# A change to a kernel

A Trainium2 kernel in raw Bass. Each change is traced through the code before it is run; then its result is given, and at the end why.

## The inputs

From the reference program:

~~~python
D_MODEL = 1024
BATCH = 1
SEQ = 256
DEPTH = 2
GRID_W = 64
CTX_LEN = 256
N_MIXERS = 2
EPS = 1e-6
N_MOD = 6
M_HEADS = 8
M_DK = 64
M_DV = 128
M_CHUNK = 64
M_CONV = 3
M_F_BIAS = 3.5
H_HEADS = 8
H_DK = 128
H_DV = 128
H_CHUNK = 32
FFN_HIDDEN = 2816
N_EXPERTS = 8
TOP_K = 2
EXPERT_HIDDEN = 2816
F32 = jnp.float32
kernel_name = 'hybrid_mlstm_hgrn2_moe_dit'
_drawn_inputs = setup_inputs
def setup_inputs(seed: int = 0) -> dict:
    key = jax.random.key(seed)
    keys = jax.random.split(key, 24)
    D = D_MODEL
    n_even = (DEPTH + 1) // 2
    n_odd = DEPTH // 2
    m_in = 2 * M_HEADS * M_DK + 2 * M_HEADS * M_DV + 4 * M_HEADS
    h_in = 3 * H_HEADS * H_DK + 2 * H_HEADS * H_DV
    def nrm(k, shape, scale):
        return jax.random.normal(k, shape, jnp.float32) * scale
    gate_offset = jnp.tile(jnp.array([0.0, M_F_BIAS, 0.0, M_F_BIAS], jnp.float32)[:, None], (1, M_HEADS))
    return {
        'x': nrm(keys[0], (BATCH, SEQ, D), 1.0),
        'c': nrm(keys[1], (BATCH, D), 1.0),
        'ctx': nrm(keys[2], (BATCH, CTX_LEN, D), 1.0),
        'c_ctx': nrm(keys[3], (D,), 1.0),
        'mod_w': nrm(keys[4], (DEPTH, D, N_MOD * D), 0.5 * D ** -0.5),
        'mod_b': nrm(keys[5], (DEPTH, N_MOD * D), 0.02),
        'norm_g': 1.0 + nrm(keys[6], (DEPTH, 4, D), 0.1),
        'm_w_in': nrm(keys[7], (n_even, D, m_in), D ** -0.5),
        'm_b_gate': gate_offset + nrm(keys[8], (n_even, 4, M_HEADS), 0.5),
        'm_w_conv': nrm(keys[9], (n_even, M_CONV, 2 * M_HEADS * M_DK), M_CONV ** -0.5),
        'm_g_head': 1.0 + nrm(keys[10], (n_even, M_HEADS * M_DV), 0.1),
        'm_w_out': nrm(keys[11], (n_even, M_HEADS * M_DV, D), (M_HEADS * M_DV) ** -0.5),
        'h_w_in': nrm(keys[12], (n_odd, D, h_in), D ** -0.5),
        'h_b_f': nrm(keys[13], (n_odd, 2, H_HEADS * H_DK), 0.1),
        'h_lb_raw': nrm(keys[14], (n_odd, 2, H_HEADS * H_DK), 1.0),
        'h_g_head': 1.0 + nrm(keys[15], (n_odd, H_HEADS * H_DV), 0.1),
        'h_w_out': nrm(keys[16], (n_odd, H_HEADS * H_DV, D), (H_HEADS * H_DV) ** -0.5),
        'f_w_gu': nrm(keys[17], (n_even, D, 2 * FFN_HIDDEN), D ** -0.5),
        'f_w_down': nrm(keys[18], (n_even, FFN_HIDDEN, D), FFN_HIDDEN ** -0.5),
        'e_w_router': nrm(keys[19], (n_odd, D, N_EXPERTS), D ** -0.5),
        'e_b_router': nrm(keys[20], (n_odd, N_EXPERTS), 0.01),
        'e_w_gu': nrm(keys[21], (n_odd, N_EXPERTS, D, 2 * EXPERT_HIDDEN), D ** -0.5),
        'e_w_down': nrm(keys[22], (n_odd, N_EXPERTS, EXPERT_HIDDEN, D), EXPERT_HIDDEN ** -0.5),
    }
def setup_inputs(seed=0):
    import zlib
    import numpy as np
    out = dict(_drawn_inputs(seed))
    spreads = {}
    factors = {'h_b_f': 2.876, 'e_b_router': 8.0}
    for name, (base, spread) in spreads.items():
        noise = np.random.default_rng([zlib.crc32(name.encode()), seed]).standard_normal(out[name].shape)
        drawn = base * np.exp(spread * noise) if base else spread * noise
        out[name] = jnp.asarray(drawn.astype(out[name].dtype))
    for name, factor in factors.items():
        out[name] = (out[name] * factor).astype(out[name].dtype)
    return out
~~~

## The kernel

This version passes the check below. Parts that the changes do not touch are left out, as marked.

~~~python
from contextlib import ExitStack
import concourse.bass as bass
from concourse import mybir
from concourse.alu_op_type import AluOpType as ALU
F32 = mybir.dt.float32
F32R = mybir.dt.float32r
I32 = mybir.dt.int32
U8 = mybir.dt.uint8
ACT = mybir.ActivationFunctionType
AX = mybir.AxisListType
P = 128
D = 1024
KD = D // P
CTX, LAT = 256, 256
T = CTX + LAT
NT = T // P
HALF = 512
EPS = 1e-6
N_MOD = 6
HEADS = 8
DV = 128
M_DK = 64
# ... lines 23 to 34 left out
RING = 2
SLOT = KD * HALF
# ... lines 37 to 41 left out
E_UP_UNITS = tuple((pair, side, sum(E_CHUNKS[pair][:u]), m)
# ... lines 43 to 55 left out
        self.engine, self.sem, self.n = engine, sem, 0
# ... lines 57 to 106 left out
    for first in range(0, FC, F_GROUP):
# ... lines 108 to 118 left out
    for first in (D, 0, 4 * D):
# ... lines 120 to 125 left out
class Background:
# ... lines 127 to 202 left out
    def take(self, dve, q, n, bank):
# ... lines 204 to 206 left out
        if self.is_gate(q):
# ... lines 208 to 210 left out
            self.nc.vector.tensor_tensor(gate, gate, k.ps[:, bank, :], ALU.mult).then_inc(self.taken, 1)
        else:
            j0, j1 = streams[0], streams[-1] + 1
            self.nc.vector.tensor_copy(k.mod_cols[:, m, :, j0:j1],
                                       k.ps[:, bank, 0:2 * KD].rearrange("p (c j) -> p c j", j=2)[:, :, j0:j1]).then_inc(self.taken, 1)
# ... lines 216 to 219 left out
class SideVector:
# ... lines 221 to 238 left out
    def multiply(self, act, n):
# ... lines 240 to 244 left out
        self.nc.scalar.activation(self.product, self.slots[c % 2], ACT.Copy, scale=self.k.c_cols[:, c, j:j + 1]).then_inc(self.scaled, 1)
# ... lines 246 to 261 left out
    def take(self, dve, bank):
        dve.wait_ge(self.summed, 1)
        self.nc.vector.tensor_copy(self.k.mod_cols[:, self.m, :, :],
                                   self.k.ps[:, bank, 0:2 * KD].rearrange("p (c j) -> p c j", j=2)).then_inc(self.taken, 1)
# ... lines 266 to 272 left out
def opening(k):
# ... lines 274 to 285 left out
    rows = k.ex[0:2, 2 * D:3 * D].rearrange("p (b n) -> p b n", b=2)
    staged = [x.rearrange("p (c n) -> p c n", c=KD) for x in k.first_units]
    with nc.Block() as block:
# ... lines 289 to 305 left out
        def _(pool):
# ... lines 307 to 314 left out
            pool.iota(iota_i[:, 0:384], pattern=[[1, 384]], base=0, channel_multiplier=0).then_inc(iota_made, 1)
            pool.iota(iota_i[:, 384:400], pattern=[[0, 2], [1, 8]], base=8, channel_multiplier=0).then_inc(iota_made, 1)
# ... lines 317 to 327 left out
        def _(act):
# ... lines 329 to 344 left out
            def copy_row(n):
# ... lines 346 to 348 left out
                nc.scalar.activation(rows[0:2, n % 2, :], k.ps[0:2, 2 + n % 2, :], ACT.Copy).then_inc(row_copied, 1)
# ... lines 350 to 416 left out
        def _(dve):
# ... lines 418 to 424 left out
            nc.vector.tensor_tensor(k.lb_exp[:, :], k.lb_raw[:, :], k.lb_raw[:, :], ALU.subtract).then_inc(lb_ready, 1)
# ... lines 426 to 473 left out
def norm_in(k, name, which, tiles, column_major=False, u_cols=None):
# ... lines 475 to 478 left out
    t0, t1 = tiles[0], tiles[-1] + 1
# ... lines 480 to 487 left out
    with nc.Block() as block:
# ... lines 489 to 503 left out
        def _(dve):
            dve.wait_ge(root, 1)
            nc.vector.reciprocal(k.rstd[:, t0:t1], k.rms[:, t0:t1]).then_inc(recip, 1)
# ... lines 507 to 524 left out
def residual_scalar(k, act, r, tiles, copies, summed=None):
    nc = k.nc
    if copies:
        for n, i in enumerate(tiles):
            act.wait_ge(r.ready, r.ready_value(i, 0))
            nc.scalar.activation(k.tok[:, i, 0:HALF], k.ps[:, r.bank(i, 0), :], ACT.Copy).then_inc(r.copied_a, 1)
# ... lines 531 to 540 left out
def residual_vector(k, dve, r, tiles, which, copies):
    nc = k.nc
    if copies:
        for n, i in enumerate(tiles):
            dve.wait_ge(r.ready, r.ready_value(i, 1))
            nc.vector.tensor_copy(k.tok[:, i, HALF:D], k.ps[:, r.bank(i, 1), :]).then_inc(r.copied_b, 1)
# ... lines 547 to 553 left out
def residual_sems(k, name, bank, ready_value):
    r = Names()
    r.bank, r.ready_value = bank, ready_value
# ... lines 557 to 559 left out
class TileTail:
    def __init__(self, k, name, gate, norm, banks, u, column_major, t0=0):
# ... lines 562 to 565 left out
        self.links, self.t0 = 0, t0
# ... lines 567 to 574 left out
    def squares_of_resid(self, act, i):
        k = self.k
        act.wait_ge(self.added, i - self.t0 + 1)
        self.nc.scalar.activation(k.tok[:, i, :], k.resid[:, i, :], ACT.Square, accum_out=k.ssq2[:, i:i + 1]).then_inc(self.squared2, 1)
        act.wait_ge(self.squared2, i - self.t0 + 1)
        self.nc.scalar.activation(k.rms2[:, i:i + 1], k.ssq2[:, i:i + 1], ACT.Sqrt, bias=k.eps[:, 0:1], scale=1.0 / D).then_inc(self.root2, 1)
    def normalize(self, act, i):
        k = self.k
        act.wait_ge(self.recip2, i - self.t0 + 1)
        self.nc.scalar.activation(k.tok[:, i, :], k.resid[:, i, :], ACT.Copy, scale=k.rstd2[:, i:i + 1]).then_inc(self.normed, 1)
    def into_resid(self, dve, i, parts):
        k, nc = self.k, self.nc
        dve.wait_ge(self.root, i - self.t0 + 1)
# ... lines 588 to 597 left out
    def reciprocal(self, dve, i):
        k = self.k
        dve.wait_ge(self.root2, i - self.t0 + 1)
        self.nc.vector.reciprocal(k.rstd2[:, i:i + 1], k.rms2[:, i:i + 1]).then_inc(self.recip2, 1)
    def turn(self, pe, i):
        k = self.k
        pe.wait_ge(self.normed, i - self.t0 + 1)
# ... lines 605 to 614 left out
    def shifted_by_scalar(self, act, j):
        k = self.k
        act.wait_ge(self.turned, 2 * j + 2 - self.t0)
# ... lines 618 to 621 left out
    def shifted_by_vector(self, dve, j):
        k = self.k
        dve.wait_ge(self.turned, 2 * j + 2 - self.t0)
# ... lines 625 to 628 left out
class Pieces:
    def __init__(self, k, name, u0, kinds, jobs, ready, high, low, u_raw=None, late=None, order=None, behind=None):
        self.nc, self.s, self.u0, self.kinds, self.jobs, self.ready = k.nc, k.stream, u0, kinds, jobs, ready
        self.high, self.low, self.u_raw = high, low, u_raw
# ... lines 633 to 648 left out
    def parts(self, p):
        high, low = self.late[p] if p in self.late else (self.high[p % 2], self.low[p % 2])
# ... lines 651 to 655 left out
    def split_high(self, act, p):
# ... lines 657 to 662 left out
        self.nc.scalar.activation(self.parts(p)[0], self.raw(p), ACT.Copy).then_inc(self.high_done, 1)
    def split_low(self, dve, p):
# ... lines 665 to 667 left out
        high, low = self.parts(p)
        self.nc.vector.tensor_tensor(low, self.raw(p), high.bitcast(F32), ALU.subtract).then_inc(self.low_done, 1)
    def split_u_high(self, act):
        for c in range(KD):
            self.nc.scalar.activation(self.k.u_high[:, c, :], self.u_raw[:, c, :], ACT.Copy).then_inc(self.u_high_done, 1)
            if c in (1, 3):
                self.split_high(act, c // 2)
    def split_u_low(self, dve):
        for c in range(KD):
            dve.wait_ge(self.u_high_done, c + 1)
            self.nc.vector.tensor_tensor(self.k.u_low[:, c, :], self.u_raw[:, c, :], self.k.u_high[:, c, :].bitcast(F32),
                                         ALU.subtract).then_inc(self.u_low_done, 1)
            if c in (1, 3):
                self.split_low(dve, c // 2)
def mlstm_in(k):
# ... lines 683 to 696 left out
    with nc.Block() as block:
# ... lines 698 to 717 left out
        def _(pe):
# ... lines 719 to 758 left out
            for r in range(24):
# ... lines 760 to 768 left out
                if r == 18:
                    for n, bank in enumerate((5, 6, 7, 0)):
                        bg.sum(pe, 0, n, bank, 0)
# ... lines 772 to 774 left out
                if r == 20:
                    pe.wait_ge(scan_ready, 1)
                    for q, src in enumerate((k.scan_a, k.scan_a_rev, k.scan_e, k.scan_e_rev)):
# ... lines 778 to 782 left out
        def _(act):
# ... lines 784 to 790 left out
            def copy(r):
                if r < 8:
                    act.wait_ge(conv_done, r + 1)
                    nc.scalar.activation(k.qk[:, r, :], pre[:, (r % 2) * HALF:(r % 2 + 1) * HALF], ACT.Silu).then_inc(job_copied, 1)
                elif r < 16:
                    i, half = r % 4, (r - 8) // 4
                    act.wait_ge(job_ready, r + 1)
                    nc.scalar.activation(k.vaug[:, i, 4 * half:4 * half + 4, 0:DV],
                                         k.ps[:, 1 + r % 4, :].rearrange("p (h d) -> p h d", h=4), ACT.Copy).then_inc(job_copied, 1)
# ... lines 800 to 830 left out
        def _(dve):
# ... lines 832 to 840 left out
            def scan_sums():
# ... lines 842 to 844 left out
                chain.link(nc.vector.scalar_tensor_tensor(out=t, in0=z, scalar=0.0, in1=t, op0=ALU.min, op1=ALU.subtract))
                chain.link(nc.vector.tensor_tensor_scan(z, t, k.zeros[0:16, :], 0.0, ALU.add, ALU.add))
                chain.link(nc.vector.scalar_tensor_tensor(out=i_sum, in0=k.ps[0:16, 6, :], scalar=k.gate_bias[0:16, 0:1],
                                                          in1=z, op0=ALU.add, op1=ALU.subtract))
# ... lines 849 to 879 left out
            for r in range(18, 24):
                w.split_low(dve, r + 2)
                if r == 18:
                    for n, bank in enumerate((5, 6, 7, 0)):
                        bg.take(dve, 0, n, bank)
# ... lines 885 to 891 left out
SEEN = {0: [(0, 4), (1, 4), (2, 4), (3, 4)], 1: [(0, 4), (0, 4), (2, 3), (2, 4)]}
SOURCES = {0: [[0], [0, 1], [0, 1, 2], [0, 1, 2, 3]], 1: [[0, 1], [1], [0, 1, 2, 3], [0, 1, 3]]}
def head_sums(k, first, end):
    return k.head_sum.rearrange("p (i h) -> p i h", h=HEADS)[:, :, first:end]
def scale_heads(k, engine, n, i, first, end):
    heads = k.tok[:, i, first * DV:end * DV].rearrange("p (h c) -> p h c", c=DV)
    scales = k.head_sum[:, n * HEADS + first:n * HEADS + end].unsqueeze(2).to_broadcast([P, end - first, DV])
# ... lines 899 to 903 left out
def mlstm_heads(k):
    nc = k.nc
    scored, spread, weighed, probs = k.sem("a_scored"), k.sem("a_spread"), k.sem("a_weighed"), k.sem("a_probs")
# ... lines 907 to 909 left out
    decay = k.ex[:, 0:4 * HALF].rearrange("p (s t) -> p s t", s=NT)
    part = k.ex[:, 4 * HALF:6 * HALF].rearrange("p (b t) -> p b t", b=2)
    turns = 2 * HEADS
    V_STEP, V_FIRST = 171, (5 * HALF, 6 * HALF + 345)
    flat_ps = k.ps.rearrange("p b n -> p (b n)")
    def value_of(d, i):
        at = V_FIRST[d] + i * V_STEP
        return flat_ps[:, at:at + DV + 1]
    def values_of(d, first, n):
        own = value_of(d, 0)
# ... lines 920 to 925 stand in the diff
        def _(sp):
# ... lines 927 to 936 stand in the diff
                for j in range(NT):
                    bank, col = score_cols(j)
                    t0 = 0 if j < 2 else 256
                    last = nc.tensor.matmul(k.ps[:, bank, col + t0:col + T], k.qk[base:base + 64, 4 + h // 2, j * P:(j + 1) * P],
                                            k.qk[base:base + 64, h // 2, t0:T], start=True, stop=True)
                last.then_inc(scored, 1)
            def spread_m(n):
                h, d = n // 2, n % 2
                if n >= 2:
# ... lines 946 to 951 left out
            def values(n):
# ... lines 953 to 956 left out
                for i in (0, 1, 2, 3) if d == 0 else (1, 2, 3, 0):
# ... lines 958 to 960 left out
                    for m, j in enumerate(js):
# ... lines 962 to 974 left out
                    values(n - 1)
            values(turns - 1)
        @block.scalar
        def _(act):
            def squares_of(h):
                act.wait_ge(added, h + 1)
                if h >= 2:
                    act.wait_ge(squares, NT * (h - 1))
                for i in range(NT):
# ... lines 984 to 989 stand in the diff
                nc.scalar.activation(k.m_high[0:16, d, :], src[0:16, :], ACT.Copy).then_inc(m_split, 1)
            for n in range(turns):
                h, d = n // 2, n % 2
                if n >= 5 and n % 2:
                    squares_of((n - 5) // 2)
                act.wait_ge(spread, n + 1)
                for j in range(NT):
                    t0, t1 = (x * P for x in SEEN[d][j])
                    if n:
# ... lines 999 to 1004 stand in the diff
            nc.scalar.activation(sums, sums, ACT.Sqrt, bias=k.eps[:, 0:1], scale=1.0 / DV).then_inc(rooted, 1)
        @block.vector
        def _(dve):
            chain = Chain(dve, own)
            for d, src in enumerate((k.scan_m, k.scan_m_rev)):
                dve.wait_ge(m_split, 2 * d + 2)
                nc.vector.tensor_tensor(k.m_low[0:16, d, :], src[0:16, :], k.m_high[0:16, d, :].bitcast(F32), ALU.subtract).then_inc(m_split, 1)
            def weigh(n):
                h, d = n // 2, n % 2
                dve.wait_ge(scored, h + 1)
                if n >= 2:
                    dve.wait_ge(turn_done, n - 1)
                for j in range(NT):
                    t0, t1 = (x * P for x in SEEN[d][j])
                    bank, col = score_cols(j)
                    dve.wait_ge(weighed, 4 * n + j + 1)
                    nc.vector.scalar_tensor_tensor(out=prob[:, n % 2, j, t0:t1], in0=k.ps[:, bank, col + t0:col + t1],
                                                   scalar=SHIFT, in1=decay[:, j, t0:t1], op0=ALU.mult,
                                                   op1=ALU.mult).then_inc(probs, 1)
            def finish(n):
                h, d = n // 2, n % 2
                dve.wait_ge(turn_done, n + 1)
                out_den, out_values = values_of(d, DV, 1).rearrange("p i c -> p (i c)"), values_of(d, 0, DV)
                den = k.den[:, n % 2, :]
                chain.link(nc.vector.tensor_tensor(den, out_den, k.e_cols[:, :, 8 * d + h], ALU.max))
                chain.link(nc.vector.scalar_tensor_tensor(out=den, in0=out_den, scalar=-1.0, in1=den,
                                                          op0=ALU.mult, op1=ALU.max))
                chain.link(nc.vector.reciprocal(den, den))
                if n >= 2:
# ... lines 1034 to 1043 stand in the diff
            chain.link(nc.vector.reciprocal(sums, sums))
            scale_all(k, nc.vector, 0, 4)
        @block.gpsimd
        def _(pool):
            def add(h):
                pool.wait_ge(summed, 2 * h + 2)
                hv = k.tok[:, :, h * DV:(h + 1) * DV]
                pool.tensor_tensor(hv, part[:, 0, :].rearrange("p (i c) -> p i c", i=NT),
                                   part[:, 1, :].rearrange("p (i c) -> p i c", i=NT), ALU.add).then_inc(added, 1)
            pool.memset(k.zero_rows, 0.0).then_inc(zeros_made, 1)
            for n in range(turns):
                d = n % 2
                pool.wait_ge(probs, 4 * n + 4)
                flat = k.u_area[:, d * NT * T:(d + 1) * NT * T]
                diag = bass.AP(flat.tensor, flat.offset, [list(flat.ap[0]), [T + P, NT], [1, P]])
                sign = 1 if d == 0 else -1
                pool.affine_select(out=diag, in_=diag, compare_op=ALU.is_ge, fill=0.0, base=0,
# ... lines 1061 to 1063 left out
            add(HEADS - 1)
def mixer_out(k, name, unit, tiles, gain0, gate_of, column_major, heads_scaled, u_next, vector=None):
    nc, s, u0 = k.nc, k.stream, k.plan[unit]
    n_t = len(tiles)
    t0 = tiles[0]
# ... lines 1069 to 1071 left out
    tail = TileTail(k, name + "_tail", 0, 1, k.ps.rearrange("p (b j t) n -> p j b t n", b=2, j=2), u_next, False, t0)
    late = {4 + q: tuple(k.late_rows[:, n * W_PIECE:(n + 1) * W_PIECE] for n in (2 * q, 2 * q + 1)) for q in range(2)}
    bg, scaled = k.bg, k.sem(name + "_scaled")
    w = Pieces(k, name, u0, ["rows"] * 2, [range(n_t), range(n_t, 2 * n_t)], first_half, k.out_parts[:2], k.out_parts[2:], late=late,
               order={4: 2, 5: 3, 6: 0, 7: 1}, behind={6: 2, 7: 3})
    width = n_t * P
    col0 = t0 * P
    sums_of = lambda n: k.head_sum[:, n * HEADS + 4:(n + 1) * HEADS]
    split_behind = (0, 2, 5, 7)
    h_cols = k.big[:, 0:KD * T].rearrange("p (c t) -> p c t", c=KD)
    with nc.Block() as block:
# ... lines 1083 to 1096 left out
        def _(act):
            if heads_scaled:
                h = HEADS - 1
                for i in tiles:
                    nc.scalar.activation(k.junk[:, i * DV:(i + 1) * DV], k.tok[:, i, h * DV:(h + 1) * DV], ACT.Square,
                                         accum_out=k.head_sum[:, i * HEADS + h:i * HEADS + h + 1]).then_inc(squared, 1)
                act.wait_ge(squared, n_t)
                sums = head_sums(k, h, HEADS)
                nc.scalar.activation(sums, sums, ACT.Sqrt, bias=k.eps[:, 0:1], scale=1.0 / DV).then_inc(rooted, 1)
            else:
                for n, i in enumerate(tiles):
# ... lines 1108 to 1111 left out
            for h in range(HEADS):
                act.wait_ge(cols_copied, h + 1)
                nc.scalar.activation(k.u_high[:, h, col0:col0 + width], h_cols[:, h, col0:col0 + width], ACT.Copy).then_inc(w.u_high_done, 1)
# ... lines 1115 to 1118 left out
            for n, i in enumerate(tiles):
# ... lines 1120 to 1124 left out
            rest = k.ssq_b[:, t0:t0 + n_t]
            nc.scalar.activation(rest, rest, ACT.Identity, bias=k.eps[:, 0:1], scale=1.0 / D).then_inc(rest_ready, 1)
            act.wait_ge(rest_ready, 1)
            def squares_of_y(i):
                n = i - t0
# ... lines 1130 to 1135 left out
            squares_of_y(t0)
# ... lines 1137 to 1148 left out
        def _(dve):
            def low(h):
                dve.wait_ge(w.u_high_done, h + 1)
                cols = slice(col0, col0 + width)
                nc.vector.tensor_tensor(k.u_low[:, h, cols], h_cols[:, h, cols], k.u_high[:, h, cols].bitcast(F32),
                                        ALU.subtract).then_inc(w.u_low_done, 1)
            def last_head():
                dve.wait_ge(rooted, 1)
                sums = head_sums(k, HEADS - 1, HEADS)
                nc.vector.reciprocal(sums, sums).then_inc(own, 1)
                dve.wait_ge(own, 1)
                heads = k.tok[:, :, (HEADS - 1) * DV:HEADS * DV]
                nc.vector.tensor_tensor(heads, heads, sums.to_broadcast([P, NT, DV]), ALU.mult).then_inc(normed, 1)
            if not heads_scaled:
                for n in range(n_t):
                    dve.wait_ge(squared, n + 1)
                    nc.vector.tensor_reduce(out=sums_of(n), in_=k.sq[:, n, 0:HALF].rearrange("p (h c) -> p h c", h=HEADS // 2),
                                            op=ALU.add, axis=AX.X).then_inc(own, 1)
            def later_heads():
                for n, i in enumerate(tiles):
# ... lines 1169 to 1171 left out
                    scale_heads(k, nc.vector, n, i, HEADS // 2, HEADS).then_inc(normed, 1)
            for h in range(HEADS):
# ... lines 1174 to 1181 left out
                if h:
                    low(h - 1)
# ... lines 1184 to 1189 left out
                elif heads_scaled and h == 2:
                    scale_all(k, nc.vector, 4, HEADS - 1).then_inc(normed, 1)
                if vector and h in (3, 5):
                    bg.item(dve, vector * KD + h // 2 - 1)
            low(HEADS - 1)
# ... lines 1195 to 1216 left out
        def _(pe):
# ... lines 1218 to 1228 left out
            def products(p, i):
                half, q = p // 4, w.quarter(p)
                wh, wl = w.parts(p)
                for m in range(2):
                    c, first, final = 2 * q + m, p % 4 == 0 and m == 0, p % 4 == 3 and m == 1
                    pe.wait_ge(w.u_low_done, HEADS if half else c + 1)
# ... lines 1235 to 1263 left out
def feed_forward(k):
# ... lines 1265 to 1311 left out
    with nc.Block() as block:
# ... lines 1313 to 1326 left out
        def _(pe):
            pe.nop().then_inc(used, W_BUFS)
            def group(g, c):
                for p in range(2 * c):
                    q, side = p // 2, p % 2
                    bank = 2 * (q % 3) + side
                    if q < 3:
                        pe.wait_ge(y_added, g * 8 + (bank + 1))
# ... lines 1335 to 1401 left out
        def _(act):
            def split(g, c, p):
# ... lines 1404 to 1407 left out
                nc.scalar.activation(piece(k.fw_high, g, c, p), raw(c, p), ACT.Copy).then_inc(high_done, 1)
            def post(g, c, p):
# ... lines 1410 to 1414 left out
                elif 0 < p <= 2 * c and p % 2 == 0:
                    q -= 1
                    act.wait_ge(mult_done, g * F_GROUP + (2 + q + 1))
                    nc.scalar.activation(k.fh_high[:, q, :], hid_raw[:, q % 2, :], ACT.Copy).then_inc(hid_high, 1)
            for m in range(KD):
                nc.scalar.activation(k.u_high[:, m, :], k.u_raw[:, m, :], ACT.Copy).then_inc(u_high, 1)
# ... lines 1421 to 1445 left out
        def _(dve):
            dve.nop().then_inc(y_added, 8)
            dve.nop().then_inc(mult_done, 2)
            def split(g, c, p):
                dve.wait_ge(high_done, g * per + (p + 1))
                nc.vector.tensor_tensor(piece(k.fw_low, g, c, p), raw(c, p), piece(k.fw_high, g, c, p).bitcast(F32), ALU.subtract).then_inc(low_done, 1)
            def post(g, c, p):
# ... lines 1453 to 1457 left out
                elif 0 < p <= 2 * c and p % 2 == 0:
                    q -= 1
                    dve.wait_ge(hid_high, g * F_GROUP + (q + 1))
                    nc.vector.tensor_tensor(k.fh_low[:, q, :], hid_raw[:, q % 2, :], k.fh_high[:, q, :].bitcast(F32),
                                            ALU.subtract).then_inc(hid_low, 1)
# ... lines 1463 to 1483 left out
            for m in range(KD):
                dve.wait_ge(u_high, m + 1)
                nc.vector.tensor_tensor(k.u_low[:, m, :], k.u_raw[:, m, :], k.u_high[:, m, :].bitcast(F32), ALU.subtract).then_inc(u_low, 1)
# ... lines 1487 to 1505 left out
def hgrn_in(k):
# ... lines 1507 to 1532 left out
    with nc.Block() as block:
# ... lines 1534 to 1546 left out
        def _(pe):
            for p in range(4 * units):
# ... lines 1549 to 1558 left out
                for n in (jobs_of[u] if w.by_rows(p) else jobs_after(p)):
                    _, kind, i = jobs[n]
                    rows = kind in ("f_row", "v")
# ... lines 1562 to 1586 left out
        def _(act):
            def take(n):
                u, kind, i = jobs[n]
# ... lines 1590 to 1595 left out
                elif kind == "f_col":
                    c = (u % 2) * 4 + i
                    col = (u // 2) * KD + c
                    nc.scalar.activation(k.f_cols[:, u // 2, c, :], k.ps[:, n % BANKS, 0:LAT], ACT.Sigmoid,
                                         bias=k.vcol[:, 104 + col:105 + col]).then_inc(copied_a, 1)
# ... lines 1601 to 1615 left out
        def _(pool):
            pool.memset(bg.bias_rows[7], 0.0).then_inc(bg.cleared, 1)
            pool.wait_ge(lb_in, 32)
            pool.tensor_tensor(lb, lb, lb, ALU.subtract).then_inc(lb_row, 1)
        @block.vector
        def _(dve):
            chain = Chain(dve, own)
            def take(n):
                u, kind, i = jobs[n]
# ... lines 1625 to 1633 left out
                elif kind == "f_col":
                    dve.wait_ge(*freed(n))
                    c = (u % 2) * 4 + i
                    col = (u // 2) * KD + c
# ... lines 1638 to 1672 left out
def hgrn_pairs(k):
# ... lines 1674 to 1698 left out
    with nc.Block() as block:
        @block.tensor
        def _(pe):
# ... lines 1702 to 1725 left out
            for level in range(-1, LEVELS + 1):
                for g in range(2):
# ... lines 1728 to 1743 left out
                    for i in range(2):
                        bank = bank_of(n, i)
# ... lines 1746 to 1771 left out
        def _(dve):
# ... lines 1773 to 1776 left out
            def take(level, g):
                n = (level + 1) * 2 + g
                for i in range(2):
                    bank = bank_of(n, i)
# ... lines 1781 to 1829 left out
        def _(act):
# ... lines 1831 to 1834 left out
            def keep_state(m):
                act.wait_ge(stated, m + 1)
                nc.scalar.activation(k.state[:, 4 * m:4 * m + 4, :], k.ps[:, 6 + m % 2, :].rearrange("p (h c) -> p h c", h=4),
                                     ACT.Copy).then_inc(copied, 1)
# ... lines 1839 to 1871 left out
            for g in range(2):
                n = (LEVELS + 1) * 2 + g
                for i in range(2):
                    act.wait_ge(paired, 2 * n + i + 1)
                    nc.scalar.activation(k.pair_cross[:, g, i, :, :], k.ps[:, bank_of(n, i), :].rearrange("p (h t) -> p h t", h=G),
                                         ACT.Copy).then_inc(cross_taken, 1)
# ... lines 1878 to 1942 left out
def routing(k):
# ... lines 1944 to 1947 left out
    L, EQ, CAND, OH1, OH2, L2, _, SEL = (r[:, n, :, :] for n in range(8))
    V1, V2, IDX, W1, W2, EX = (r[:, 8 + n // 4, :, 2 * (n % 4):2 * (n % 4) + 1] for n in range(6))
    per = lambda v: v.to_broadcast([P, 2, EXPERTS])
    with nc.Block() as block:
# ... lines 1952 to 1966 left out
        def _(act):
            for i in range(2):
                nc.scalar.activation(k.tok_high[:, i, :], k.tok[:, 2 + i, :], ACT.Copy).then_inc(parts, 1)
            act.wait_ge(k.e_loaded[0], 16)
            for p in range(2):
                nc.scalar.activation(piece(k.w_high, p), raw_piece(k, p), ACT.Copy).then_inc(k.e_high_done, 1)
# ... lines 1973 to 1975 left out
            nc.scalar.activation(piece(k.w_high, 2), raw_piece(k, 2), ACT.Copy).then_inc(k.e_high_done, 1)
        @block.vector
        def _(dve):
# ... lines 1979 to 1983 left out
            nc.vector.tensor_tensor(piece(k.w_low, 0), raw_piece(k, 0), piece(k.w_high, 0).bitcast(F32),
                                    ALU.subtract).then_inc(k.e_low_done, 1)
# ... lines 1986 to 1998 left out
            nc.vector.tensor_tensor(EX, V2, V1, ALU.subtract).then_inc(diff, 1)
# ... lines 2000 to 2019 left out
    (_, m), n, b = chunks_of(p % (2 * E_UNITS)), width_of(p % (2 * E_UNITS)), p % E_BUFS
# ... lines 2021 to 2023 left out
    (_, m), n, b, j = chunks_of(p), width_of(p), p % 2, p // 2
    slot = k.e_ring[:, (j % E_RING) * E_SLOT:(j % E_RING + 1) * E_SLOT]
    return slot[:, 0:2 * m * n].rearrange("p (c n) -> p c n", c=m)[:, :, b * n:(b + 1) * n]
def load_expert_unit(k, sp, e, j):
    slot = k.e_ring[:, (j % E_RING) * E_SLOT:(j % E_RING + 1) * E_SLOT]
    if j < len(E_UP_UNITS):
        pair, side, c, m = E_UP_UNITS[j]
        first, n = E_COLS[2 * pair][0], 2 * E_COLS[2 * pair][1]
# ... lines 2032 to 2036 left out
def experts(k):
# ... lines 2038 to 2062 left out
    def tile_of(p):
        if p >= Y0:
            return None
        pair, side, c, m = E_UP_UNITS[p // 2]
        return (2 * pair + p % 2, side) if c + m == KD else None
    def rows_of_tile(t):
        first, n = E_COLS[t]
# ... lines 2070 to 2076 left out
    with nc.Block() as block:
# ... lines 2078 to 2167 left out
        def _(pe):
# ... lines 2169 to 2217 left out
            def one_expert(it, final):
# ... lines 2219 to 2230 left out
                for p in range(Y0):
                    pair, side, c, m = E_UP_UNITS[p // 2]
                    b = p % 2
                    if c == 0:
                        pe.wait_ge(S.hid_done if side else S.silu_ready, it * TILES + 2 * pair + b + 1)
# ... lines 2236 to 2255 left out
        def _(act):
            def split(it, p):
# ... lines 2258 to 2261 left out
                nc.scalar.activation(piece(k.w_high, p), raw_piece(k, p), ACT.Copy).then_inc(S.high_done, 1)
            def first_list_rows():
                act.wait_ge(S.gathered, 1)
                for half in range(2):
                    nc.scalar.activation(k.list_rows[:, half * HALF:(half + 1) * HALF], k.ps[:, 4 + half, :], ACT.Copy).then_inc(S.rows_copied, 1)
# ... lines 2267 to 2272 left out
            def list_high(m):
                act.wait_ge(S.list_made, m + 1)
                act.wait_ge(S.list_made_a, m + 1)
                nc.scalar.activation(k.list_h, k.list_raw, ACT.Copy).then_inc(S.list_high, 1)
# ... lines 2277 to 2281 left out
            def keep_y(it, half):
# ... lines 2283 to 2285 left out
                nc.scalar.activation(k.y_rows[:, half * HALF:(half + 1) * HALF], k.ps[:, 4 + half, :], ACT.Copy).then_inc(S.y_kept, 1)
# ... lines 2287 to 2290 left out
            def y_high(it, half):
                act.wait_ge(S.used, it * PIECES + (E_BUFS + PIECES - 1 + half))
                nc.scalar.activation(k.ey_high[:, half * HALF:(half + 1) * HALF], k.ps[:, 4 + half, :], ACT.Copy).then_inc(S.y_high, 1)
            def one_expert(it, final):
                for p in range(PIECES):
# ... lines 2296 to 2301 left out
                    if p - 1 in HIDDEN_TURNS:
# ... lines 2303 to 2305 left out
                        nc.scalar.activation(k.hid_h[:, first:first + m, :],
                                             k.ps[:, 7 - t % 2, 0:m * P].rearrange("p (f t) -> p f t", f=m), ACT.Copy).then_inc(S.hid_high, 1)
                    if p == 9 and final:
                        act.wait_ge(S.pturned, 1)
                        nc.scalar.activation(k.place_cols[:, :], k.ps[:, 6, 0:256], ACT.Copy).then_inc(S.pcopied, 1)
# ... lines 2311 to 2335 left out
        def _(dve):
# ... lines 2337 to 2339 left out
            def split(it, p):
                dve.wait_ge(S.high_done, it * PIECES + (p + 1))
                nc.vector.tensor_tensor(piece(k.w_low, p), raw_piece(k, p), piece(k.w_high, p).bitcast(F32), ALU.subtract).then_inc(S.low_done, 1)
# ... lines 2343 to 2352 left out
            def list_low(m):
                dve.wait_ge(S.list_high, m + 1)
                nc.vector.tensor_tensor(k.list_l, k.list_raw, k.list_h.bitcast(F32), ALU.subtract).then_inc(S.list_low, 1)
# ... lines 2356 to 2372 left out
            def one_expert(it, final):
                for p in range(PIECES):
# ... lines 2375 to 2382 left out
                    if p - 1 in HIDDEN_TURNS:
# ... lines 2384 to 2386 left out
                        nc.vector.tensor_tensor(k.hid_l[:, first:first + m, :],
                                                k.ps[:, 7 - t % 2, 0:m * P].rearrange("p (f t) -> p f t", f=m),
                                                k.hid_h[:, first:first + m, :].bitcast(F32), ALU.subtract).then_inc(S.hid_low, 1)
# ... lines 2390 to 2402 left out
            def y_low(half):
                dve.wait_ge(S.y_high, half + 1)
                cols = slice(half * HALF, (half + 1) * HALF)
                nc.vector.tensor_tensor(k.ey_low[:, cols], k.ps[:, 4 + half, :], k.ey_high[:, cols].bitcast(F32), ALU.subtract).then_inc(S.y_low, 1)
# ... lines 2407 to 2420 left out
            for i in range(2):
# ... lines 2422 to 2424 left out
                for half in range(2):
                    cols = slice(half * HALF, (half + 1) * HALF)
# ... lines 2427 to 2429 left out
def hybrid_mlstm_hgrn2_moe(nc, a, out, stages=99):
    with ExitStack() as stack:
        def sb(name, shape, dtype=F32):
            return stack.enter_context(nc.sbuf_tensor(name, shape, dtype))
        stage_sems = []
        def sem(name):
            stage_sems.append(nc.alloc_semaphore(name))
            return stage_sems[-1]
        k = Names()
        k.nc, k.a, k.out, k.sem = nc, a, out, sem
        resid_at = -(-nc.sbuf_base // 32) * 32
# ... lines 2441 to 2446 left out
        k.ones, k.ident, k.before, k.after = (sb(n, [P, P]) for n in ("ones", "ident", "before", "after"))
# ... lines 2448 to 2467 left out
        k.head_sum = sb("head_sum", [P, NT * HEADS])
        base = -(-nc.sbuf_base // 64) * 64
        def at(name, words, first, dtype=F32):
            return nc.alloc_sbuf_tensor_at(name, [P, words], dtype, offset=base + 4 * first)[:, :]
        chunked = lambda area: area.rearrange("p (c t) -> p c t", c=KD)
        k.u_area = at("u_area", KD * T, 0)
        k.u_cols = k.u_area.rearrange("p (c t) -> p c t", c=KD)
        k.u_high, k.u_low = chunked(at("u_high", KD * T, 0, F32R)), chunked(at("u_low", KD * T, KD * T, F32R))
        k.ring = at("ring", RING * SLOT, 2 * KD * T)
        bg_at = 2 * KD * T + RING * SLOT
        bg_area = at("bg_area", 4 * D, bg_at)
        k.bg_ring = bg_area[:, 0:2 * D]
        big_words = 2 * KD * T + NT * HEADS * VST
        big_at = bg_at + 4 * D
        k.big = at("big", big_words, big_at)
        k.u_raw = chunked(k.big[:, KD * T:2 * KD * T])
        parts = W_BUFS * W_PIECE
        k.fh_high, k.fh_low = (at(n, F_GROUP * T, big_at + m * F_GROUP * T, F32R).rearrange("p (f t) -> p f t", f=F_GROUP)
                               for m, n in enumerate(("fh_high", "fh_low")))
        k.fd_high, k.fd_low = (at(n, 4 * D, m * 4 * D, F32R).rearrange("p (f n) -> p f n", f=4) for m, n in enumerate(("fd_high", "fd_low")))
        k.u_turned = chunked(k.ex)
        k.fw_high = at("fw_high", parts, big_at + 2 * F_GROUP * T, F32R)
        k.fw_low = at("fw_low", parts, big_at + 2 * F_GROUP * T + parts, F32R)
        k.qk = k.big[:, 0:KD * T].rearrange("p (c t) -> p c t", c=KD)
        k.o_cols = k.big[:, KD * T:2 * KD * T].rearrange("p (c t) -> p c t", c=KD)
        k.vaug = k.big[:, 2 * KD * T:big_words].rearrange("p (i h c) -> p i h c", i=NT, h=HEADS)
        k.sq = k.big[:, 2 * KD * T:2 * KD * T + NT * D].rearrange("p (i n) -> p i n", i=NT)
        k.late_rows = at("late_rows", 4 * D, big_at + 2 * KD * T, F32R)
# ... lines 2496 to 2503 left out
        k.joined = at("joined", KD * LAT, KD * T).rearrange("p (c t) -> p c t", c=KD)
# ... lines 2505 to 2507 left out
        k.m_high, k.m_low = (at(n, 2 * T, KD * T + m * 2 * T, F32R).rearrange("p (d t) -> p d t", d=2) for m, n in enumerate(("m_high", "m_low")))
        k.m_pick = at("m_pick", 16, KD * T + 4 * T, F32R)
        k.zero_rows = at("zero_rows", D, KD * T + 4 * T + 64)
        k.lists = nc.dram_tensor("expert_rows", [LIST_BLOCKS, P, D], F32, kind="Internal").ap()
# ... lines 2512 to 2525 left out
        k.ps = stack.enter_context(nc.psum_tensor("ps", [P, 8, HALF], F32))
        k.x_in = stack.enter_context(nc.semaphore("x_in"))
        k.stream = WeightStream(k.ring, [stack.enter_context(nc.semaphore(f"loaded{i}")) for i in range(RING)])
        plan_stream(k)
        k.q_fac = k.stream.slot(k.plan["h_out"] + 1).rearrange("p (d c t) -> p d c t", d=2, c=KD)
        k.first_units = [k.u_area, at("first_unit1", KD * T, KD * T), bg_area, k.big[:, 0:KD * T]]
        k.bg = Background(k, lambda name: stack.enter_context(nc.semaphore(name)))
        near, far = ({j: bg_area[:, (2 + j) * D:(3 + j) * D] for j in range(2)}, {j: k.ex[:, (2 + j) * D:(3 + j) * D] for j in range(2)})
        k.bg.acc = {q: far if q in (3, 5) else {1: near[0]} if q >= 6 else near for q in range(9)}
        k.bias_zero = k.gate[:, 1, 0, :]
        k.bg.bias_rows = {q: k.bias_zero if q < 2 else k.junk if q < 7 else near[1] for q in range(9)}
        words = 4 * NT * D
        resid_first, tok_first, ex_first, junk_first = ((resid_at - base + n * words) // 4 for n in (0, 1, 3, 4))
        spare = big_at + big_words
        m_parts = [at(f"m_part{n}", W_PIECE, first, F32R) for n, first in
                   enumerate((tok_first + HALF, tok_first + HALF + D, tok_first + HALF + 2 * D, spare))]
        h_parts = [at(f"h_part{n}", W_PIECE, first, F32R) for n, first in
# ... lines 2543 to 2548 stand in the diff
            k.tok_high = at("tok_high", 2 * D, first_word + 2 * NT * D, F32R).rearrange("p (i n) -> p i n", i=2)
            k.tok_low = at("tok_low", 2 * D, first_word + NT * D, F32R).rearrange("p (i n) -> p i n", i=2)
        def place_ring():
            assert E_RING * E_SLOT == RING * SLOT + 4 * D
            k.e_ring = at("e_ring", E_RING * E_SLOT, 2 * KD * T)
            k.e_loaded = [sem(f"e_loaded{i}") for i in range(E_RING)]
        def place_experts():
            for first, end, group in ((0, 2 * KD * T, (("w_high3", E_PIECE, F32R), ("e_hid", 2 * HALF, F32), ("hid_h", FC * P, F32R),
                                                       ("list_h", KD * P, F32R), ("list_l", KD * P, F32R))),
# ... lines 2558 to 2563 left out
                                      (ex_first, ex_first + HALF, (("places", 2 * P, F32R), ("place_cols", 2 * P, F32R)))):
                for name, words, dtype in group:
                    area[name] = at(name, words, first, dtype)
                    first += words
# ... lines 2568 to 2588 left out
        for n, stage in enumerate(order[:stages]):
# ... lines 2590 to 2598 left out
def kernel(**inputs):
# ... lines 2600 to 2604 left out
    for name in _INS:
        array = _np.ascontiguousarray(inputs[name])
        arrays[f"in_{name}_dram"] = array
        args[name] = nc.dram_tensor(f"in_{name}_dram", array.shape, mybir.dt.from_np(array.dtype), kind="ExternalInput").ap()
    out = nc.dram_tensor("out_0_dram", inputs["x"].shape, F32, kind="ExternalOutput").ap()
# ... lines 2610 to 2612 left out
~~~

## The check

Each version is built for the chip and then run in the instruction-level simulator with its race detector on. The run must end, and the outputs must be finite and agree with the reference within bounds. A version can fail by a data race, a semaphore race, a deadlock, NaN or inf, wrong values, a read of memory that it has not written, or a refusal by the build. The simulator fills memory that was never written with NaN and refuses most reads of bytes that still belong to an earlier tile.

## Change 1, to the kernel above

~~~diff
--- before.py
+++ after.py
@@ -920,6 +920,12 @@
         return bass.AP(own.tensor, own.offset + first, [list(own.ap[0]), [V_STEP, NT], [1, n]])
     def score_cols(j):
         return (j, 0) if j < 2 else (2, (j - 2) * 256 - 256)
+    split_q, split_k, low_q, low_k = k.sem("a_split_q"), k.sem("a_split_k"), k.sem("a_low_q"), k.sem("a_low_k")
+    twice_in = [k.sem(f"a_twice_in{n}") for n in range(2)]
+    PAIRS = HEADS // 2
+    own_rows, other_rows = (slice(0, M_DK), slice(M_DK, P)), (slice(M_DK, P), slice(0, M_DK))
+    stacks = lambda pair, kind, odd: k.stacks[(pair - 1) % 2][kind][odd]
+    words = lambda pair, kind, odd: k.stack_words[(pair - 1) % 2][kind][odd]
     zeros_made, lists_zeroed = k.sem("a_zeros_made"), k.sem("a_lists_zeroed")
     with nc.Block() as block:
         @block.sync
@@ -927,10 +933,38 @@
             sp.wait_ge(zeros_made, 1)
             sp.dma_start(k.lists.rearrange("b p n -> p b n"),
                          k.zero_rows.unsqueeze(1).to_broadcast([P, LIST_BLOCKS, D])).then_inc(lists_zeroed, 16)
+            for pair in range(1, PAIRS):
+                sp.wait_ge(split_q, 2 * pair)
+                for odd in range(2):
+                    stack = words(pair, "q_high", odd)
+                    sp.dma_start(stack[other_rows[odd], :], stack[own_rows[odd], :]).then_inc(twice_in[pair % 2], 16)
+                sp.wait_ge(low_q, 2 * pair)
+                for odd in range(2):
+                    stack = words(pair, "q_low", odd)
+                    sp.dma_start(stack[other_rows[odd], :], stack[own_rows[odd], :]).then_inc(twice_in[pair % 2], 16)
+                sp.wait_ge(low_k, 2 * pair)
+                for odd in range(2):
+                    sp.dma_start(words(pair, "k", odd)[other_rows[odd], :], k.k_low_words[own_rows[odd], :]).then_inc(twice_in[pair % 2], 16)
             sp.wait_ge(lists_zeroed, 16)
         @block.tensor
         def _(pe):
+            def stacked_scores(h):
+                pe.wait_ge(probs, 8 * h)
+                pair, odd = h // 2, h % 2
+                if not odd:
+                    pe.wait_ge(twice_in[pair % 2], 96 * ((pair + 1) // 2))
+                keys = stacks(pair, "k", odd)
+                for j in range(NT):
+                    bank, col = score_cols(j)
+                    t0 = 0 if j < 2 else 256
+                    out = k.ps[:, bank, col + t0:col + T]
+                    for m, kind in enumerate(("q_high", "q_low")):
+                        last = nc.tensor.matmul(out, keys[:, j * P:(j + 1) * P], stacks(pair, kind, odd)[:, t0:T],
+                                                start=(m == 0), stop=(m == 1))
+                last.then_inc(scored, 1)
             def scores(h):
+                if h >= 2:
+                    return stacked_scores(h)
                 if h:
                     pe.wait_ge(probs, 8 * h)
                 base = (h % 2) * 64
@@ -984,6 +1018,17 @@
                     at = ((h % 2) * NT + i) * DV
                     nc.scalar.activation(k.junk[:, at:at + DV], k.tok[:, i, h * DV:(h + 1) * DV], ACT.Square,
                                          accum_out=k.head_sum[:, i * HEADS + h:i * HEADS + h + 1]).then_inc(squares, 1)
+            def high(pair, what):
+                if pair == 3 and what == "q":
+                    act.wait_ge(scored, 4)
+                if pair >= 2 and what == "k":
+                    act.wait_ge(twice_in[(pair - 1) % 2], 96 * (pair // 2))
+                for odd in range(2):
+                    rows = own_rows[odd]
+                    if what == "q":
+                        nc.scalar.activation(stacks(pair, "q_high", odd)[rows, :], k.qk[rows, pair, :], ACT.Copy).then_inc(split_q, 1)
+                    else:
+                        nc.scalar.activation(stacks(pair, "k", odd)[rows, :], k.qk[rows, 4 + pair, :], ACT.Copy).then_inc(split_k, 1)
             nc.scalar.activation(k.m_pick[0:16, :], k.ident[0:16, 0:16], ACT.Copy).then_inc(m_split, 1)
             for d, src in enumerate((k.scan_m, k.scan_m_rev)):
                 act.wait_ge(m_split, 2 * d + 1)
@@ -999,6 +1044,8 @@
                         act.wait_ge(probs, 4 * (n - 1) + j + 1)
                     nc.scalar.activation(decay[:, j, t0:t1], k.ps[:, 3 + d, t0:t1], ACT.Exp, scale=-1.0,
                                          bias=k.a_cols[:, j, 8 * d + h:8 * d + h + 1]).then_inc(weighed, 1)
+                if n // 4 + 1 < PAIRS and n % 4 < 2:
+                    high(n // 4 + 1, "qk"[n % 4])
             squares_of(HEADS - 2)
             act.wait_ge(squares, NT * (HEADS - 1))
             sums = head_sums(k, 0, HEADS - 1)
@@ -1034,10 +1081,23 @@
                     dve.wait_ge(added, n // 2)
                 nc.vector.tensor_tensor(part[:, d, :].rearrange("p (i c) -> p i c", i=NT), out_values,
                                         den.unsqueeze(2).to_broadcast([P, NT, DV]), ALU.mult).then_inc(summed, 1)
+            def low(pair, what):
+                for odd in range(2):
+                    rows = own_rows[odd]
+                    if what == "q":
+                        dve.wait_ge(split_q, 2 * (pair - 1) + odd + 1)
+                        nc.vector.tensor_tensor(stacks(pair, "q_low", odd)[rows, :], k.qk[rows, pair, :],
+                                                words(pair, "q_high", odd)[rows, :], ALU.subtract).then_inc(low_q, 1)
+                    else:
+                        dve.wait_ge(split_k, 2 * (pair - 1) + odd + 1)
+                        nc.vector.tensor_tensor(k.k_low[rows, :], k.qk[rows, 4 + pair, :],
+                                                words(pair, "k", odd)[rows, :], ALU.subtract).then_inc(low_k, 1)
             for n in range(turns):
                 weigh(n)
                 if n:
                     finish(n - 1)
+                if n // 4 + 1 < PAIRS and n % 4 in (1, 2):
+                    low(n // 4 + 1, "qk"[n % 4 - 1])
             finish(turns - 1)
             dve.wait_ge(rooted, 1)
             sums = head_sums(k, 0, HEADS - 1)
@@ -2543,6 +2603,13 @@
                    enumerate((resid_first, resid_first + D, junk_first, spare))]
         k.out_parts = [at(f"out_part{n}", W_PIECE, (resid_at - base + 3 * words) // 4 + n * W_PIECE, F32R) for n in range(4)]
         k.m_parts_high, k.m_parts_low, k.h_high, k.h_low = m_parts[:2], m_parts[2:], h_parts[:2], h_parts[2:]
+        gate_spare, ex_spare, low_spare = (resid_at - base + 2 * words) // 4 + 3 * D, ex_first + 3 * D, KD * T + 4 * T + 64 + D
+        stack_at = ({"q_high": (bg_at, bg_at + HALF), "q_low": (bg_at + D, bg_at + D + HALF), "k": (bg_at + 2 * D, bg_at + 2 * D + HALF)},
+                    {"q_high": (gate_spare, gate_spare + HALF), "q_low": (ex_spare, ex_spare + HALF), "k": (bg_at + 3 * D + HALF, low_spare)})
+        k.stacks, k.stack_words = ([{kind: [at(f"{name}{n}_{kind}{odd}", HALF, first, dtype) for odd, first in enumerate(firsts)]
+                                     for kind, firsts in stack_at[n].items()} for n in range(2)]
+                                   for name, dtype in (("stack", F32R), ("stack_words", F32)))
+        k.k_low, k.k_low_words = at("k_low", HALF, bg_at + 3 * D, F32R), at("k_low_words", HALF, bg_at + 3 * D)
         area = {}
         def place_tokens():
             first_word = (resid_at - base) // 4
~~~

### Trace

1. The hunks in order.
- Hunk 1: new semaphores `split_q`, `split_k`, `low_q`, `low_k`, `twice_in[0..1]`; `PAIRS` = 4; row halves 0:64 and 64:128; `stacks` (F32R) and `words` (F32), set index `(pair - 1) % 2`.
- Hunk 2: SP issues six SBUF to SBUF DMAs per pair 1..3 into `other_rows`, each +16 on `twice_in[pair % 2]`; PE gains `stacked_scores` for h ≥ 2, banks 0 to 2.
- Hunk 3: ACT `high` writes the own rows of `q_high` or `k`; waits on `scored`, `twice_in`.
- Hunk 4: `high` is called after the exps of turns 0, 1, 4, 5, 8, 9.
- Hunk 5: DVE `low` writes `q_low` and `k_low`, called at turns 1, 2, 5, 6, 9, 10.
- Hunk 6: addresses of the stacks and of `k_low`.

2. Arithmetic. Keys for odd = 0 hold k_high in rows 0:64 and k_low in rows 64:128 (DMA from `k.k_low_words[own_rows[odd], :]`). `q_high` and `q_low` each hold the same 64 rows twice. The two matmuls give (k_high + k_low)·q_high + (k_high + k_low)·q_low, the full product. `k.qk[rows, pair, :]` and `4 + pair` match the old `h // 2` and `4 + h // 2` with `base = (h % 2) * 64`. The indices agree.

3. PSUM flags. j = 2 writes bank 2 columns 0:256 (col −256), j = 3 columns 256:512 (col 0). The groups run in sequence: start j2, stop j2, start j3, stop j3. The Trainium skill, "PSUM — Partial Sum Buffer", states that a first matmul clears bits and not data, so j2's finished sum survives. `pe.wait_ge(probs, 8 * h)` still frees the banks.

4. Operands. Matmul inputs are F32R on all 128 partitions. DVE's two SBUF inputs share `rows`, so they start in one quadrant. The DMAs go F32 to F32 with no cast, 64 partitions by 2 KiB, through dim 0. These are legal. The bytes that the DMAs write under `stack_words` are read under `stack`; the build's treatment of that is not printed.

5. Counts on `split_*` and `low_*`. Each call adds 2. DVE waits `2 * (pair - 1) + odd + 1`: 1, 2; 3, 4; 5, 6. SP waits `2 * pair`: 2, 4, 6. Each semaphore has one incrementing engine, and the values match.

6. Counts on `twice_in`. Pair 1 adds 96 to [1], pair 2 adds 96 to [0], pair 3 brings [1] to 192. PE waits `96 * ((pair + 1) // 2)`: 96, 96, 192. ACT waits `96 * (pair // 2)` on `[(pair - 1) % 2]`: pair 2 on [1] ≥ 96, pair 3 on [0] ≥ 96. Can pair 3's increments fill the first 96 of [1]? Its first DMA needs `split_q` ≥ 6, which follows `act.wait_ge(scored, 4)`; scores(3) follows PE's wait at h = 2, and ACT's own wait came at turn 5. Both waits for 96 pass before pair 3 issues anything.

7. Reuse of set 0 by pair 3. ACT's `q_high` write follows `scored` ≥ 4, so heads 2 and 3 have finished reading. The later ACT `k` write sits behind that wait. DVE's `q_low` write waits `split_q` ≥ 5, and the DMAs wait `split_q` ≥ 6 and onward. Pair 1's DMA and DVE reads of set 0 are covered by `twice_in[1]` ≥ 96 through PE. Closed by `act.wait_ge(scored, 4)`.

8. Reuse of `k_low`. Pair p−1's DMAs read it, and DVE rewrites it for pair p after `split_k`. ACT increments `split_k` for pair p only after `twice_in[(pair - 1) % 2]` reaches its full count, which includes those DMAs. The chain holds for pairs 2 and 3.

9. Deadlock. ACT at turn 5 needs pair 1's DMAs, which need `low_k` ≥ 2 from DVE turn 2: that needs `scored` ≥ 2 and `split_k` from ACT turn 1. ACT at turn 8 needs `scored` ≥ 4; scores(3) needs `probs` ≥ 24 (turns up to 5) and pair 1, and weigh(6), which ACT's turn 7 already awaited, needs the same value. PE at h = 4 needs pair 2 from DVE turn 6; at h = 6, pair 3 from turn 10, which needs no scores past scores(5). The PE loop order is left out; on the printed waits no cycle forms.

10. Addresses in `bg_area` (4·D = 4096 words). Set 0 takes words 0:3072 in six pieces of 512, `k_low` 3072:3584, set 1's even key 3584:4096. They are disjoint. The same words are `k.bg_ring` (0:2048) and `near` (2048:4096), which holds `k.bg.acc` for q in 0, 1, 2, 4 and, in `near[0]`, for q >= 6. In `mlstm_in`, `bg.take(dve, 0, n, bank)` consumes vector 0 at r = 18. Whether a partial sum or a prefetched ring slot lives across this stage rests on `Background` and the left-out lines.

11. `low_spare`. `zero_rows` starts at KD·T + 4·T + 64 = 6208 and ends at 7232; `low_spare` = 7232 runs to 7744, under `k.ring` at 8192. `m_high` and `m_low` take 4096:6144, `m_pick` 6144:6160, and `prob` shares `u_area` 0:4096. No overlap appears.

12. `ex_spare`. `ex_first` is 3·words from `resid_at`, and `ex` is 4096 words (`chunked(k.ex)`). `decay` takes 0:2048 and `part` 2048:3072; `ex_spare` takes 3072:4096, clear of both. It aliases `far[1]`, used for q in (3, 5). A question of units: `words = 4 * NT * D` = 16384 is bytes, divided by 4 gives 4096 words per area, so the step is consistent.

13. `gate_spare` is words 3072:4096 of area 2, the last D words. `place_tokens` puts `tok_high` at 2·NT·D, the same area. Its declaration is left out. If it is `k.gate` of shape [P, 2, 2, D], these words are `gate[:, 1, 1, :]`, while `k.bias_zero = k.gate[:, 1, 0, :]` is words 2048:3072 and stays untouched. The printed gate update reads `gate` before multiplying, and the line that first fills it is left out. The only printed take before this stage is vector 0.

14. Written before read. Each stack gets own rows from ACT or DVE and other rows from a DMA, all 512 columns, before PE's `twice_in` wait passes. The key's own rows come before `split_k`, then `low_k`, then the DMA that PE awaits. Each DMA source is written under the F32R name and read under the F32 name at the same address, after its semaphore.

15. Neighbours. SP's new DMAs come behind `zeros_made`, set by Pool's first instruction. SP has no direct wait on pair 3's DMAs, but PE waits for 192 inside the block. No wait is removed. The growth is six semaphores and no new space.

16. Weighing. No printed line yields a certain fault. The riskiest new access is DVE's rewrite of `k_low` under the earlier pair's DMA reads, closed by `act.wait_ge(twice_in[(pair - 1) % 2], 96 * (pair // 2))` through `split_k`; next is pair 3's rewrite of set 0, closed by `act.wait_ge(scored, 4)`. The open risks are live data in `bg_area`, `ex` or the gate area, and the alias of DMA-written bytes read as F32R, neither shown by the printed lines. The version is expected to pass.

Verdict before the run: it passes the check (chance of passing: 66 in 100).

### Result

The version read memory that it had not written, or went out of bounds.

~~~text
RuntimeError: Attempt to read data for sbuf tensor stack_words0_q_high0_92 (id: 87) accessed memory that's potentially conflicting with
  - stack0_q_high0_80 (line 2531, 
~~~

## Trying a fix

The message, cut after "(line 2531,", refuses a read through `stack_words0_q_high0_92` (id 87) because its bytes conflict with `stack0_q_high0_80`; 2531 belongs to the latter. Hunk 6 calls `at` twice for each address, once as F32R and once as F32, which makes two tensors. ACT's `high(1, "q")` writes the first name. Then DVE's `low` or SP's first DMA reads the second, after `split_q` but under a name that never wrote those bytes. The order is right; the ownership is not. The repair needs one tensor with an F32 view, as `high.bitcast(F32)` gives in `split_low`. Mending the definitions serves every reader through `words`, and also makes the DMA-written halves belong to the tensor that PE reads. `k_low` and `k_low_words` have the same slip.

~~~diff
--- before.py
+++ after.py
@@ -2607,8 +2607,9 @@
         stack_at = ({"q_high": (bg_at, bg_at + HALF), "q_low": (bg_at + D, bg_at + D + HALF), "k": (bg_at + 2 * D, bg_at + 2 * D + HALF)},
                     {"q_high": (gate_spare, gate_spare + HALF), "q_low": (ex_spare, ex_spare + HALF), "k": (bg_at + 3 * D + HALF, low_spare)})
-        k.stacks, k.stack_words = ([{kind: [at(f"{name}{n}_{kind}{odd}", HALF, first, dtype) for odd, first in enumerate(firsts)]
-                                     for kind, firsts in stack_at[n].items()} for n in range(2)]
-                                   for name, dtype in (("stack", F32R), ("stack_words", F32)))
-        k.k_low, k.k_low_words = at("k_low", HALF, bg_at + 3 * D, F32R), at("k_low_words", HALF, bg_at + 3 * D)
+        k.stacks = [{kind: [at(f"stack{n}_{kind}{odd}", HALF, first, F32R) for odd, first in enumerate(firsts)]
+                     for kind, firsts in stack_at[n].items()} for n in range(2)]
+        k.stack_words = [{kind: [part.bitcast(F32) for part in parts_of] for kind, parts_of in group.items()} for group in k.stacks]
+        k.k_low = at("k_low", HALF, bg_at + 3 * D, F32R)
+        k.k_low_words = k.k_low.bitcast(F32)
         area = {}
         def place_tokens():
~~~

ACT, DVE and the DMAs now write each stack through one tensor, and DVE, SP and PE read that same tensor, so the conflict named in the message cannot recur for the stacks or `k_low`. Addresses, counts and waits stay the same, and F32 to F32 DMAs still need no cast. The remaining risks are a build rule on F32R operands filled by a DMA, and live data of left-out stages in `bg_area`, `ex` or the gate area. Chance of passing: 77 in 100.

The patched version passed the check.

The run confirms that one tensor per address, read through `.bitcast(F32)`, ends the refusal that the message names, with none arising for the other stacks or `k_low`, and that no live data in `bg_area`, `ex` or the gate area broke the result; the patched version was not run on a chip. Addresses, instructions and waits are as before, so the program does the same work: the patch corrects ownership in the simulator's books and only quiets the check. It gives up nothing of the change. The `k_low` part was not tested alone.

## Why change 1 failed

The rule comes from the check: the simulator refuses most reads of bytes that belong to another tensor, and two `at(...)` calls at one offset make two tensors, not two views. The passing kernel also overlays tensors by address, but its splits kept the writer's name, as in `k.m_high[0:16, d, :].bitcast(F32)`. By the code, both names cover the same offsets and the first reads of the `q_high` words wait on `split_q`, so only the checker objects; not run on a chip.

The trace in hindsight. Step 14 held the fact and passed it: "Each DMA source is written under the F32R name and read under the F32 name at the same address, after its semaphore." It assumed that an ordered write to the address makes the read legal under any name. Step 4 saw the reverse crossing, DMA-written rows read under `stack`, and set it aside as a build treatment that "is not printed"; the check does state the simulator's rule on bytes of an earlier tile. Its "These are legal" holds for alignment, dtype and partitions, but not for the check, which refuses the DVE and DMA reads through `words`. Step 16 listed that alias as an open risk, "neither shown by the printed lines", which is false: the double allocation is printed in hunk 6. The same step's "No printed line yields a certain fault" is false too, since the own rows are read under the twin name on every schedule, and it ranked two accesses that are properly ordered as the riskiest. The patched version removes every such crossing. The semaphore counts in steps 5 and 6 recount correctly.

To carry over. When a change allocates a second tensor over the same bytes, to get another dtype or for any other reason, check under which name each byte is written before its first read; the simulator refuses most reads under the twin name even when a semaphore orders them, while `.bitcast` of the written tensor keeps the name.
